# A change to a kernel

A Trainium2 kernel in raw Bass. Each change is traced through the code before it is run; then its result is given, and at the end why.

## The inputs

From the reference program:

~~~python
D_MODEL = 1024
BATCH = 1
SEQ = 1024
DEPTH = 2
CHUNK = 64
EPS = 1e-6
CONV_WIDTH = 3
CONV_DIM = D_MODEL // 2
RET_HEADS = 4
RET_HEAD_DIM = (D_MODEL // 2) // RET_HEADS
RET_DIM = RET_HEADS * RET_HEAD_DIM
ROPE_THETA = 10000.0
SB_HEADS = 8
SB_HEAD_DIM = D_MODEL // SB_HEADS
SB_DIM = SB_HEADS * SB_HEAD_DIM
SB_BLOCK = 128
FFN_MULT_OF = 256
D_FF = -(-8 * D_MODEL // (3 * FFN_MULT_OF)) * FFN_MULT_OF
EVEN_IN = 3 * CONV_DIM + 4 * RET_DIM
N_EVEN = (DEPTH + 1) // 2
N_ODD = DEPTH // 2
kernel_name = 'hybrid_conv_retention_stickbreaking_adaln_trunk'
_drawn_inputs = setup_inputs
def setup_inputs(seed: int = 0) -> dict:
    key = jax.random.key(seed)
    ks = jax.random.split(key, 17)
    def nrm(k, shape, fan_in, mult=1.0):
        return jax.random.normal(k, shape, jnp.float32) * (mult * fan_in ** -0.5)
    def gain(k, shape):
        return 1.0 + 0.02 * jax.random.normal(k, shape, jnp.float32)
    return {
        'x': jax.random.normal(ks[0], (BATCH, SEQ, D_MODEL), jnp.float32),
        'c': jax.random.normal(ks[1], (BATCH, D_MODEL), jnp.float32),
        'ada_w': nrm(ks[2], (DEPTH, D_MODEL, 6 * D_MODEL), D_MODEL, 0.5),
        'ada_b': 0.02 * jax.random.normal(ks[3], (DEPTH, 6 * D_MODEL), jnp.float32),
        'norm_mix_g': gain(ks[4], (DEPTH, D_MODEL)),
        'norm_ffn_g': gain(ks[5], (DEPTH, D_MODEL)),
        'ev_w_in': nrm(ks[6], (N_EVEN, D_MODEL, EVEN_IN), D_MODEL),
        'ev_conv_w': nrm(ks[7], (N_EVEN, CONV_WIDTH, CONV_DIM), CONV_WIDTH),
        'ev_ret_norm_g': gain(ks[8], (N_EVEN, RET_DIM)),
        'ev_w_out': nrm(ks[9], (N_EVEN, CONV_DIM + RET_DIM, D_MODEL), CONV_DIM + RET_DIM),
        'od_w_qkv': nrm(ks[10], (N_ODD, D_MODEL, 3 * SB_DIM), D_MODEL),
        'od_q_norm_g': gain(ks[11], (N_ODD, SB_HEAD_DIM)),
        'od_k_norm_g': gain(ks[12], (N_ODD, SB_HEAD_DIM)),
        'od_w_out': nrm(ks[13], (N_ODD, SB_DIM, D_MODEL), SB_DIM),
        'ffn_w_gate': nrm(ks[14], (DEPTH, D_MODEL, D_FF), D_MODEL),
        'ffn_w_up': nrm(ks[15], (DEPTH, D_MODEL, D_FF), D_MODEL),
        'ffn_w_down': nrm(ks[16], (DEPTH, D_FF, D_MODEL), D_FF),
    }
def setup_inputs(seed=0):
    import zlib
    import numpy as np
    out = dict(_drawn_inputs(seed))
    spreads = {}
    factors = {'norm_mix_g': 4.834,
     'norm_ffn_g': 25.08,
     'ev_ret_norm_g': 64.0,
     'od_q_norm_g': 200.0,
     'od_k_norm_g': 200.0,
     'od_w_qkv': 4.283,
     'od_w_out': 4.28}
    for name, (base, spread) in spreads.items():
        noise = np.random.default_rng([zlib.crc32(name.encode()), seed]).standard_normal(out[name].shape)
        drawn = base * np.exp(spread * noise) if base else spread * noise
        out[name] = __import__('jax').numpy.asarray(drawn.astype(out[name].dtype))
    for name, factor in factors.items():
        out[name] = (out[name] * factor).astype(out[name].dtype)
    return out
~~~

## The kernel

This version passes the check below. Parts that the changes do not touch are left out, as marked.

~~~python
from contextlib import ExitStack
import concourse.bass as bass
from concourse import mybir
F32 = mybir.dt.float32
F32R = mybir.dt.float32r
ALU = mybir.AluOpType
ACT = mybir.ActivationFunctionType
P = 128
T = 1024
D = 1024
KT = D // P
H = 512
# ... lines 13 to 21 left out
EPS = 1e-6
HEAD = 128
# ... lines 24 to 67 left out
RET_MISC = [("v", 0)]
for _u in range(UNITS):
    if _u % 2 == 0:
        RET_MISC += [("k", _u), ("s", _u)]
    if _u + 1 < UNITS:
        RET_MISC += [("v", _u + 1)]
    RET_MISC += [("stat", _u), ("ada", _u)]
# ... lines 75 to 81 left out
PHASES = [
    ("start", 1, dict(step=8, misc=2)),
    ("norm0", 1, dict(misc=2)),
    ("conv", 2, dict(slab=6, step=12, misc=1, ada=4)),
    ("ret", 1, dict(slab=16, step=32, misc=len(RET_MISC), ada=32)),
    ("out0", 1, dict(slab=8, step=16)),
    ("norm1", 1, dict(misc=2)),
    ("ffa0", 1, dict()),
    ("ffb0", 1, dict(slab=22, step=112, misc=10, ada=40)),
    ("norm2", 1, dict(misc=2)),
    ("qkv0", 1, dict(slab=3, step=6, misc=6)),
    ("heads", 3, dict(slab=6, step=12, misc=12)),
    ("head6", 1, dict(slab=3, step=6, misc=6)),
    ("head7", 1, dict()),
    ("out1", 1, dict(slab=8, step=16)),
    ("norm3", 1, dict(misc=2)),
# ... lines 98 to 114 left out
    def at(self, kind, phase, i, k):
        static = self.base[phase].get(kind, 0) + k
        return static, static + i * self.per[phase].get(kind, 0)
def build(nc, a):
# ... lines 119 to 121 left out
    with ExitStack() as ctx:
        sem = lambda name: ctx.enter_context(nc.semaphore(name))
        base = (nc.sbuf_base + 63) // 64 * 64
        KB = 1024
        def at(name, off, shape, dt=F32):
            return nc.alloc_sbuf_tensor_at(name, [P] + shape, dt, offset=base + off)
        XO, HO, WO, RO, QO, CO = 0, 32 * KB, 96 * KB, 144 * KB, 152 * KB, 200 * KB
        xT = at("xT", XO, [KT, T])
# ... lines 130 to 136 left out
        ident, ones_mean, ones_head = consts[:, 0, :], consts[:, 3, :], consts[:, 4, :]
        split_c = at("split_c", CO + 3584, [4, P], F32R)
# ... lines 139 to 160 left out
        f_y_ = at("f_y", XO, [4, T])
        f_sil_ = at("f_sil", XO + 16 * KB, [4, T])
        f_hid_ = at("f_hid", XO, [2, T])
        f_stg_ = at("f_stg", XO + 8 * KB, [2, 2, T], F32R)
# ... lines 165 to 168 left out
        f_first = at("f_first", XO + 16 * KB, [4, T])
# ... lines 170 to 173 left out
        ada_raw = [at(f"ada_raw{n}", QO + (37 + 4 * n) * KB, [KT // ADA_PIECES, ADA_COLS]) for n in range(2)]
        ada_acc = at("ada_acc", QO + 45 * KB, [4, P])
        csb = [at(f"csb{n}", QO + 2 * KB * n, [H]) for n in range(2)]
        zb = at("zb", QO + 4 * KB, [2 + T])
        yb = [at(f"yb{n}", QO + 8 * KB + 64 + 2 * KB * n, [H]) for n in range(2)]
        ob = [at(f"ob{n}", QO + 12 * KB + 64 + 2 * KB * n, [H]) for n in range(2)]
        ob_sp = [[at(f"ob_hi{n}", QO + 16 * KB + 64 + 2 * KB * n, [H], F32R),
                  at(f"ob_lo{n}", QO + 20 * KB + 64 + 2 * KB * n, [H], F32R)] for n in range(2)]
        r_q = [[at(f"r_q{p}{n}", QO + (4 * p + 2 * n) * KB, [H], F32R) for n in range(2)] for p in range(2)]
        r_k = [[at(f"r_k{p}{n}", QO + (8 + 4 * p + 2 * n) * KB, [H], F32R) for n in range(2)] for p in range(2)]
        r_v = [[at(f"r_v{p}{n}", QO + (16 + 4 * p + 2 * n) * KB, [RT, P], F32R) for n in range(2)] for p in range(2)]
        r_kn = [at(f"r_kn{n}", QO + (24 + 2 * n) * KB, [RT, P], F32R) for n in range(2)]
        r_qd = [at(f"r_qd{n}", QO + (28 + 2 * n) * KB, [H], F32R) for n in range(2)]
        q_dec = at("q_dec", QO + 32 * KB, [H])
        r_ol = at("r_ol", QO + 34 * KB, [H], F32R)
        r_s = [at(f"r_s{n}", QO + 36 * KB + 512 * n, [P], F32R) for n in range(2)]
        trig = at("trig", XO, [2, T])
        r_t = at("r_t", XO + 8 * KB, [H])
        r_u = at("r_u", XO + 10 * KB, [H])
        r_vsb = at("r_vsb", XO + 12 * KB, [H])
        decay = at("decay", XO + 16 * KB, [H + 4])
        k_dec = at("k_dec", XO + 18 * KB + 64, [RT])
        sg = [at(f"sg{p}", XO + (20 + 2 * p) * KB, [H]) for p in range(2)]
# ... lines 197 to 202 stand in the diff
        r_oh = at("r_oh", WO + 46 * KB, [H], F32R)
        s_qk = [[[at(f"s_{n}{p}{s}", QO + (24 * p + 8 * m + 4 * s) * KB, [T], F32R)
                  for s in range(2)] for m, n in enumerate("qk")] for p in range(2)]
        s_v = [[at(f"s_v{p}{s}", QO + (24 * p + 16 + 4 * s) * KB, [KT, P], F32R)
                for s in range(2)] for p in range(2)]
        s_z = at("s_z", XO, [2, H])
        s_s32 = at("s_s32", XO + 4 * KB, [H])
        s_w32 = at("s_w32", XO + 6 * KB, [2, H])
        s_e = [at(f"s_e{n}", (XO + 10 * KB, WO + 46 * KB)[n], [H]) for n in range(2)]
        s_s = at("s_s", XO + 12 * KB, [SRING, 2, H], F32R)
        s_w = at("s_w", XO + 24 * KB, [2, 2, H], F32R)
        s_raw = [at("s_raw", WO + 32 * KB, [H]), at("s_raw1", WO + 8 * KB, [H])]
        s_sq = [at("s_sq", WO + 34 * KB, [H]), at("s_sq1", WO + 10 * KB, [H])]
        s_r = [at("s_r", WO + 36 * KB, [H]), at("s_r1", WO + 12 * KB, [H])]
        s_t = at("s_t", WO + 38 * KB, [H])
        s_vsb = at("s_vsb", WO + 40 * KB, [H])
        s_osb = at("s_osb", WO + 42 * KB, [2, H])
        s_osp = [[at(f"s_osp{h}{q}", WO + (8 + 4 * h + 2 * q) * KB, [H], F32R) for q in range(2)] for h in range(NH)]
        w_sp3 = at("w_split3", QO + 8 * KB, [2, 2, D], F32R)
        ada_first = [at(f"ada_first{n}", (WO + 16 * KB, HO + 48 * KB, HO + 32 * KB, WO + 32 * KB)[n], [KT, 4 * P]) for n in range(FIRST_ADA)]
        first_acc = [ada_acc, at("ada_acc1", QO + 20 * KB, [4, P])]
        x_junk = at("x_junk", QO, [D])
        x_col = [at(f"x_col{n}", QO + 22 * KB + 64 * n, [KT]) for n in range(4)]
# ... lines 226 to 229 left out
        psM = ctx.enter_context(nc.psum_tensor("psM", [P, H], F32))
# ... lines 231 to 260 left out
        misc_read = sem("misc_read")
# ... lines 262 to 276 left out
        o_split_hi = sem("o_split_hi")
        o_split_part = sem("o_split_part")
        o_split_lo = sem("o_split_lo")
        o_last = sem("o_last")
        out_done = sem("out_done")
        tap = sem("tap")
        ob_hi = sem("ob_hi")
        ob_lo = sem("ob_lo")
        conv_stored = [sem(f"conv_stored{n}") for n in range(2)]
        trig_in = sem("trig_in")
        decay_in = sem("decay_in")
        k_dec_done = sem("k_dec_done")
        rot = sem("rot")
        qk_hi = sem("qk_hi")
        qk_lo = sem("qk_lo")
        qd_mul = sem("qd_mul")
        qd_hi = sem("qd_hi")
        qd_lo = sem("qd_lo")
        kn_hi = sem("kn_hi")
        kn_lo = sem("kn_lo")
        rs_hi = sem("rs_hi")
        r_vhi = sem("r_vhi")
        r_z = sem("r_z")
# ... lines 300 to 305 stand in the diff
        r_olo = sem("r_olo")
        ret_stored = [sem(f"ret_stored{n}") for n in range(2)]
        m_back = [sem(f"m_back{n}") for n in range(NH)]
        fx_out = sem("fx_out")
        fx_back = [sem(f"fx_back{h}") for h in range(NH)]
        fn_ht = sem("fn_ht")
        fn_hi = sem("fn_hi")
        fb_ready = sem("fb_ready")
        fb22_ready = sem("fb22_ready")
        ft_sum = sem("ft_sum")
        ft_hi = sem("ft_hi")
        ft_ready = {n: sem(f"ft{n}_ready") for n in ("t1", "t2", "t3", "t4")}
        fr_in = [sem(f"fr_in{n}") for n in range(4)]
        fw_sum = sem("fw_sum")
        fw_hi = sem("fw_hi")
        fw_ready = sem("fw_ready")
        fp_done = sem("fp_done")
        fe_p1 = sem("fe_p1")
        fe_sil = sem("fe_sil")
        fe_y1 = sem("fe_y1")
        fe_y2 = sem("fe_y2")
        fe_t22 = sem("fe_t22")
        fe_t12 = sem("fe_t12")
# ... lines 329 to 358 left out
        def step_psum(phase, s):
            return psM[:] if (phase, s) == ("out1", 2) else psG[:, bank(phase, s)]
# ... lines 361 to 365 left out
        def M(phase, i, k):
            return C.at("misc", phase, i, k)[1] + 1
        def norm_misc(norm, h):
            return M(norm, 0, h)
        def RM(kind, u):
            return M("ret", 0, RET_MISC.index((kind, u)))
# ... lines 372 to 379 left out
        def slab_src(phase, i, s):
            if phase == "conv":
                return cols(ev_in, ((1, 2, 0)[s % 3] * CONV + (s // 3) * P) + i * (2 * P))
            if phase == "ret":
                return cols(ev_in, 3 * CONV + (2, 0, 1, 3)[s % 4] * RET_HEADS * HEAD + (s // 4) * P)
# ... lines 385 to 392 left out
            return cols(od_in, (s % 3) * SB_HEADS * HEAD + (first + s // 3) * HEAD + i * (2 * HEAD))
        STREAM = [(n, it, per["slab"]) for n, it, per in PHASES if per.get("slab")]
        WINDOW = {"conv": (6,) * 6, "ret": (6,) * 4 + (4,) * 12, "out0": (4, 4, 4, 4, 5, 6, 7, 8), "ffb0": (6,) * 22,
# ... lines 396 to 398 left out
        def SLOT(phase, s):
# ... lines 400 to 403 left out
            if phase == "ret":
# ... lines 405 to 419 left out
        ADA_AFTER = {"conv": {0: (0,), 1: (1,), 3: (2,), 4: (3,)},
                     "ret": {1: (0, 1), 5: (2, 3), 6: (4,), 7: (5,), 8: (6,), 9: (7, 8, 9, 10, 11), 10: (12,), 11: (13,),
# ... lines 422 to 447 left out
        def out_freed(eng, l, slot):
            phase = f"out{l}"
            eng.wait_ge(gemm_done, G(phase, 0, 8 + OUT_SLOTS[phase].index(slot)))
        def f_at(name):
            return 2 * TURN.index(name)
# ... lines 453 to 462 left out
        def source_wait(eng, l, i, b):
# ... lines 464 to 468 left out
            if name in SUM_OF:
                eng.wait_ge(fw_sum, 8 * f_later(l, i) + SUMS.index((SUM_OF[name], m)) + 1)
# ... lines 471 to 482 left out
        def ada_cols_of(phase, i, g):
            first_group, per = {"conv": (4, 1), "ret": (6, 0), "ffb0": (14, 0)}[phase]
# ... lines 485 to 491 left out
        end_banks = [psZ[:, 0], psZ[:, 1], psO[:], psM[:]]
# ... lines 493 to 500 left out
        def _(sp):
            def ada(phase, i, k):
# ... lines 503 to 507 left out
                l = c // MOD if phase == "ret" else 0
# ... lines 509 to 604 left out
            for phase, iters, P_ in STREAM:
# ... lines 606 to 612 left out
                def body(i):
                    for s in range(P_):
# ... lines 615 to 620 left out
                        for k in ADA_AFTER.get(phase, {}).get(s, ()):
                            ada("ret" if phase == "out0" else phase, i, k)
# ... lines 623 to 637 left out
        def _(pool):
            pool.sem_inc(slab_ready, RAW)
            def o_split(hd, h):
# ... lines 641 to 651 left out
                for q, part in enumerate(parts):
                    pool.wait_ge(o_split_hi, 2 * n + q + 1)
                    got = nc.gpsimd.tensor_tensor(lo[:, part], s_osb[:, h, part], hi[:, part].bitcast(F32), ALU.subtract)
                    got.then_inc((o_last if final else o_split_lo) if q else o_split_part, 1)
            for phase, iters, P_ in STREAM:
                def body(i):
                    for s in range(P_):
# ... lines 659 to 695 left out
                        for q in range(QUARTERS):
                            part = slice(q * D // QUARTERS, (q + 1) * D // QUARTERS)
                            pool.wait_ge(hi_done, QUARTERS * n + (q + 1))
                            lo = nc.gpsimd.tensor_tensor(slot[:, 1, part], raw[:, part], slot[:, 0, part].bitcast(F32), ALU.subtract)
# ... lines 700 to 710 left out
        def _(pe):
# ... lines 712 to 721 left out
            def misc(phase, i, k, mms):
                pe.wait_ge(misc_read, M(phase, i, k) - 1)
                for mm in mms:
                    got = mm()
                got.then_inc(misc_done, 1)
# ... lines 727 to 752 left out
            def ada_group(phase, i):
                def one(g, mk):
                    pieces = C.at("ada", phase, i, ADA_PIECES * (g + 1))[1]
                    pe.wait_ge(ada_step, ADA_FREE + 2 * pieces)
                    misc(phase, i, mk, [lambda k=k: nc.tensor.matmul(
                        psM[:, k:k + 1], ada_acc[:, k], consts[:, 5, 0:1], start=True, stop=True)
                        for k in range(4)])
                return one
            def norm_pe(norm, h):
                g = 2 * int(norm[-1]) + h
                pe.wait_ge(n_add, KT * (g + 1))
                misc(norm, 0, norm_misc(norm, h) - norm_misc(norm, 0), [lambda: nc.tensor.matmul(psM[:], ones_mean, n_sum[:], start=True, stop=True)])
            pe.wait_ge(const_in, 16 * 9)
            misc("start", 0, 0, [lambda: nc.tensor.transpose(psM[:, 0:P], vecA_raw[:], ident)])
            misc("start", 0, 1, [lambda: nc.tensor.transpose(psM[:, 0:26], vecB_raw[0:26, :], consts[0:26, 0, 0:26])])
# ... lines 768 to 772 left out
            def first_cols(n, q):
                pe.wait_ge(ada_first_sum, min(KT * (2 * n + q + 1), FIRST_SUMS))
                for k in range(4):
                    mm = nc.tensor.matmul(psM[:, 4 * n + 8 * q + k:4 * n + 8 * q + k + 1], first_acc[q][:, k], consts[:, 5, 0:1], start=True, stop=True)
                if q:
                    mm.then_inc(misc_done, 1)
            def first_direct():
                pe.wait_ge(ada_first_in[7], 16)
                for k in range(4):
                    for kt in range(4, KT):
                        nc.tensor.matmul(psM[:, 16 + k:17 + k], ada_first[3][:, kt, P * k:P * k + P], c_act[:, kt:kt + 1],
# ... lines 784 to 790 left out
            pe.wait_ge(misc_read, M("norm0", 0, 0) - 1)
# ... lines 792 to 794 left out
            def first_conv():
# ... lines 796 to 818 left out
                pe.wait_ge(misc_read, M("norm0", 0, 1) - 1)
# ... lines 820 to 839 left out
            def ret_piece(u, kind, part):
                i, h = divmod(u, NH)
                s = 4 * u + kind
                proj("ret", 0, s, 4 * i + kind, h, hT, part=part)
                if part == 1 and h == 1:
                    used("ret", 0, s)
            def v_turn(u):
                bank_wait(pe, "ret", 0, 4 * u)
                misc("ret", 0, RET_MISC.index(("v", u)), [lambda j=j: nc.tensor.transpose(
                    psM[:, P * j:P * j + P], r_vsb[:, P * j:P * j + P], ident) for j in range(RT)])
            def k_turn(u):
                pe.wait_ge(rot, 6 * u + 6)
                misc("ret", 0, RET_MISC.index(("k", u)), [lambda j=j: nc.tensor.transpose(
                    psM[:, H - P - P * j:H - P * j], r_t[:, P * j:P * j + P], ident) for j in range(RT)])
            def state(u):
                pe.wait_ge(kn_lo, u // 2 + 1)
                pe.wait_ge(misc_read, RM("v", u))
                misc("ret", 0, RET_MISC.index(("s", u)), [lambda j=j: three(
                    psM[:, 0:P], [q[:, RT - 1 - j, :] for q in r_kn], [q[:, j, :] for q in r_v[u % 2]], j == 0, j == RT - 1)
                    for j in range(RT)])
            def scores(u, t):
                n = RT * u + t
                if t == 0:
                    pe.wait_ge(qk_lo, 2 * u + 2)
                three(psZ[:, n % 2, P * t:], [q[:, P * t:P * t + P] for q in r_k[u % 2]],
                      [q[:, P * t:] for q in r_q[u % 2]], True, True).then_inc(r_z, 1)
            def o_free(u):
                if u:
                    pe.wait_ge(r_ocp, 2 * u - 1)
            def inter(u):
                pe.wait_ge(qd_lo, u // 2 + 1)
                pe.wait_ge(misc_read, RM("s", u - 1))
                o_free(u)
                three(psO[:], [q[:] for q in r_s], [q[:] for q in r_qd], True, False, skip_group_check=True)
            def pv(u, t):
                n = RT * u + t
                pe.wait_ge(r_wst, ONE + 3 * n + 3)
                if t == 0:
                    pe.wait_ge(misc_read, RM("v", u))
                    if u % 2 == 0:
                        o_free(u)
                wt = r_wp[:, n % RPAR]
# ... lines 882 to 890 stand in the diff
                        if k == 0:
                            pe.wait_ge(m_back[h], 32)
                        if k == KT - 1:
                            pe.wait_ge(r_olo, UNITS - 1 + h)
                    else:
                        if k == 0:
                            pe.wait_ge(o_back[h], 32)
                        if k == KT - 1:
                            pe.wait_ge(o_last, h + 1)
                proj(phase, 0, 8 * h + m, m, h, hT, part=part, ready=ready if m == 0 else None, only=only)
            def ret_fill(u, n):
                if u + 1 < UNITS:
                    ret_piece(u + 1, n // 2, n % 2)
                else:
                    out_piece("out0", 0, n // 2, n % 2)
            def ret_phase(u):
                ret_piece(u, 3, 0)
                ret_piece(u, 3, 1)
                scores(u, 0)
                scores(u, 1)
                if u % 2 == 0:
                    k_turn(u)
                ret_fill(u, 0)
                if u % 2:
                    inter(u)
                pv(u, 0)
                scores(u, 2)
                ret_fill(u, 1)
                pv(u, 1)
                scores(u, 3)
                ret_fill(u, 2)
                if u % 2 == 0:
                    state(u)
                pv(u, 2)
                ret_fill(u, 3)
                if u + 1 < UNITS:
# ... lines 927 to 934 stand in the diff
            ret_piece(0, 1, 0)
            ret_piece(0, 1, 1)
            v_turn(0)
            ret_piece(0, 2, 0)
            ret_piece(0, 2, 1)
            for u in range(UNITS):
                ret_phase(u)
            def out_proj(phase, norm, begun=0):
                for h in range(NH):
                    for m in range(KT):
                        if h == 0 and m < begun:
                            continue
                        out_piece(phase, h, m)
                        if h == 1:
                            used(phase, 0, 8 + m, m == KT - 1)
                            if m == STAT:
                                norm_pe(norm, 0)
            def out_turn(e):
                t, k4 = END[e]
                if e >= 4:
                    pe.wait_ge(end_read[e % 4], e // 4)
                for j in range(4):
                    mm = nc.tensor.transpose(end_banks[e % 4][:, P * j:P * j + P], xT[:, 4 * k4 + j, P * t:P * t + P], ident)
                mm.then_inc(end_done, 1)
            def gate_up(l):
# ... lines 960 to 964 left out
                first_banks = [psG[:, 0], psG[:, 1], psG[:, 2], psG[:, 3], psZ[:, 0], psZ[:, 1], psO[:], psM[:]]
# ... lines 966 to 982 left out
                def first_bank_free(e, m):
                    if e < 2:
                        bank_wait(pe, out_phase, 0, 12 + 2 * e + m)
                    elif e == 3:
                        if m:
                            pe.wait_ge(misc_read, norm_misc(norm, 1))
                        elif l == 0:
                            pe.wait_ge(r_ocp, 2 * UNITS)
# ... lines 991 to 1024 left out
            def down(phase, next_norm=None):
# ... lines 1026 to 1030 left out
                for j, pairs in enumerate(DOWN_TURNS):
                    for turn_pass in range(2):
                        h = down_half(j, turn_pass)
                        for m in range(KT):
# ... lines 1035 to 1040 left out
                            for x, pair in enumerate(pairs):
                                slab = DOWN_SLABS.index((pair, m // 4))
# ... lines 1043 to 1053 left out
                            if phase == "ffb0" and s in ADA_COLS_AT:
                                ada_group(phase, 0)(ADA_COLS_AT.index(s), ADA_COLS_AT.index(s))
# ... lines 1056 to 1073 left out
            def qkv_misc(phase, i, off, e, head):
                hd = head[0] + i * head[1]
                s, h, n = qkv_step(phase, e)
                if s < 2:
                    pe.wait_ge(s_raw_cp, 4 * hd + (n + 1))
                    sq = s_sq[qk_pair(phase, n)]
                    misc(phase, i, 2 * off + e, [lambda: nc.tensor.matmul(psM[:], ones_head, sq[:], start=True, stop=True)])
                else:
                    bank_wait(pe, phase, i, 2 * off + e)
                    misc(phase, i, 2 * off + e, [lambda j=j: nc.tensor.transpose(psM[:, P * j:P * j + P], s_vsb[:, P * j:P * j + P], ident)
                                                 for j in range(4)])
            def z_tile(par, hd, t):
# ... lines 1086 to 1096 left out
                if diag:
                    mm = nc.tensor.matmul(zb_[:, c0:c0 + P], split_c[:, 0], split_c[:, 3], start=False, stop=True, skip_group_check=True)
                mm.then_inc(s_zd, 1)
            def cum_tile(hd, t):
# ... lines 1101 to 1103 left out
                for n in range(2):
                    mm = nc.tensor.matmul(zbank[t % ZRING][:, c0:], split_c[:, 1], s_s[:, t % SRING, n, c0:], start=False, stop=n == 1, skip_group_check=True)
                mm.then_inc(s_cum, 1)
            def run_tile(hd, t):
# ... lines 1108 to 1112 left out
                for n in range(2):
                    mm = nc.tensor.matmul(s_run[:, c0:], split_c[:, 2], s_s[:, t % SRING, n, c0:], start=j == 4 * h + 3 and n == 0, stop=n == 1, skip_group_check=True)
                mm.then_inc(s_ones, 1)
            def pv_tile(par, hd, t, wait_v=None):
# ... lines 1117 to 1119 left out
                if t == 0:
                    pe.wait_ge(misc_read, hd * 6 + (C.base["qkv0"]["misc"] + 6))
# ... lines 1122 to 1142 left out
            def head(phase, i, off, hd, hd_next, par):
# ... lines 1144 to 1146 left out
                def stat(t):
                    if t in DONE:
                        qkv_misc(phase, i, off, DONE[t], hd_next)
                for t in range(1, NT):
                    slot(hd, par, t, True, lambda: fill(t), lambda: stat(t))
                slot(hd + 1, 1 - par, 0, False, misc_step=lambda: stat(NT), before=hd)
# ... lines 1153 to 1164 left out
            for k in range(KT):
                first_qkv((3, 4), k)
                if k in (1, 3, 6):
                    first_misc((1, 3, 6).index(k))
# ... lines 1169 to 1199 left out
        def _(act):
# ... lines 1201 to 1215 left out
            def fn(o, i_, f, **kw):
                return nc.scalar.activation(o, i_, f, **kw)
            def load_set(n):
                nc.scalar.add_instruction(mybir.InstLoadActFuncSet(name=nc.get_next_instruction_name(), act_func_set_id=n))
            def norm_hi(norm, h, k):
# ... lines 1221 to 1223 left out
                if which:
                    act.wait_ge(fn_ht, 16 * l + KT * h + k + 1)
                    fn(hT[0][:, h, k], xT[:, k, half(h)], ACT.Identity, bias=sh).then_inc(fn_hi, 1)
                    return
                act.wait_ge(n_ht, e + 1)
                fn(hT[0][:, h, k], n_t[k % 2][:], ACT.Identity, bias=sh).then_inc(n_hi, 1)
            def norm_squares(norm, h, x_wait, tiles_after=lambda m: ()):
                g = 2 * int(norm[-1]) + h
                for k in range(KT):
# ... lines 1233 to 1235 left out
                    fn(n_sq[k % 2][:], xT[:, k, half(h)], ACT.Square).then_inc(n_sqd, 1)
                    for tile in tiles_after(k):
                        norm_hi(norm, 0, tile)
            def norm_root(norm, h):
# ... lines 1240 to 1244 left out
                fn(n_r[:], psM[:], ACT.Ln, bias=EPS).then_inc(n_rs, 1)
                act.wait_ge(n_rs, 2 * g + 1)
                fn(n_r[:], n_r[:], ACT.Exp, scale=-0.5).then_inc(n_rs, 1)
# ... lines 1248 to 1257 left out
            fn(vecA[:], psM[:, 0:P], ACT.Copy).then_inc(misc_read, 1)
            act.wait_ge(misc_done, 2)
            fn(vecB[:], psM[:, 0:26], ACT.Copy).then_inc(misc_read, 1)
            act.wait_ge(misc_read, 2)
            fn(c_e[:], vecB[:, B_C:B_C + KT], ACT.Exp, scale=-1.0).then_inc(c_steps, 1)
            def x_squares(h):
                act.wait_ge(x_nat_in[h], 16)
                for n in range(4 * h, 4 * h + 4):
                    if n:
                        act.wait_ge(x_sq, n)
                    fn(x_junk[:], x_nat[:, n], ACT.Square, accum_out=x_col[0][:, n:n + 1]).then_inc(x_sq, 1)
            def x_column_root(h):
                c = slice(4 * h, 4 * h + 4)
                act.wait_ge(x_sq, 4 * h + 4)
                fn(x_col[1][:, c], x_col[0][:, c], ACT.Ln, scale=1.0 / D, bias=EPS).then_inc(x_rs, 1)
                act.wait_ge(x_rs, 2 * h + 1)
                fn(x_col[1][:, c], x_col[1][:, c], ACT.Exp, scale=-0.5).then_inc(x_rs, 1)
            def x_diagonal(h):
                act.wait_ge(x_newt, 5 * h + 5)
                for j in range(4):
                    fn(x_diag[h][:, j], ident, ACT.Copy, scale=x_col[1][:, 4 * h + j:4 * h + j + 1]).then_inc(x_dg, 1)
# ... lines 1279 to 1330 left out
            def v_copy(u):
                act.wait_ge(gemm_done, G("ret", 0, 4 * u))
                fn(r_vsb[:], psG[:, bank("ret", 4 * u)], ACT.Copy).then_inc(bank_read[bank("ret", 4 * u)], 1)
            def v_high(u):
# ... lines 1335 to 1337 left out
                fn(r_v[u % 2][0][:], psM[:].rearrange("p (j c) -> p j c", c=P), ACT.Copy).then_inc(r_vhi, 1)
            def gate_silu(u):
                act.wait_ge(gemm_done, G("ret", 0, 4 * u + 3))
                fn(sg[u % 2][:], psG[:, bank("ret", 4 * u + 3)], ACT.Silu).then_inc(bank_read[bank("ret", 4 * u + 3)], 1)
# ... lines 1342 to 1363 left out
            def ret_phase(u):
# ... lines 1365 to 1368 left out
                if u + 1 == UNITS:
                    act.wait_ge(qk_lo, 2 * UNITS)
                    x_reload(0)
                load_set(SILU_SET)
                gate_silu(u)
                if u >= UNITS - 2:
                    m_reload(h)
                load_set(LN_EXP_SET)
                if h == 0:
                    act.wait_ge(misc_read, RM("k", u))
                    fn(r_kn[0][:], r_u[:].rearrange("p (j c) -> p j c", c=P), ACT.Copy).then_inc(kn_hi, 1)
                if 0 < u < UNITS - 1:
                    out_low_store(u - 1)
                if u + 1 < UNITS:
                    v_copy(u + 1)
                if h == 0:
                    act.wait_ge(misc_done, RM("s", u))
                    fn(r_s[0][:], psM[:, 0:P], ACT.Copy).then_inc(rs_hi, 1)
                if u + 1 < UNITS:
                    v_high(u + 1)
                act.wait_ge(r_pv, RT * u + RT)
                if u:
                    act.wait_ge(r_on, 2 * u - 1)
# ... lines 1392 to 1401 stand in the diff
                    act.wait_ge(qd_mul, i + 1)
                    fn(r_qd[0][:], r_u[:], ACT.Copy).then_inc(qd_hi, 1)
                elif i + 1 < RET_HEADS:
                    act.wait_ge(r_wst, ONE + 3 * RT * (u + 1))
                    decays(i + 1)
            v_copy(0)
            qk_high(0, 0)
            for h in range(NH):
                act.wait_ge(conv_stored[h], 32 * 4)
            v_high(0)
            for u in range(UNITS):
                ret_phase(u)
            out_high(UNITS - 1)
            act.wait_ge(r_olo, UNITS)
            x_reload(4)
            def gate_up(l, x_wait):
                norm = f"norm{2 * l + 1}"
                def x_spill(h, ks):
                    act.dma_start(x_dram.rearrange("k p t -> p k t")[:, ks, half(h)], xT[:, ks, half(h)]).then_inc(fx_out, 16)
                def w_high(loc):
                    i, b = f_place(loc)
                    if i >= PAIRS:
                        return
                    source_wait(act, l, i, b)
# ... lines 1426 to 1554 left out
            def qkv_first(phase, i, off, e, head):
# ... lines 1556 to 1559 left out
                if m < 2:
# ... lines 1561 to 1568 left out
                    fn(sq[:], raw[:], ACT.Square).then_inc(s_raw_cp, 1)
# ... lines 1570 to 1575 left out
            def qkv_second(phase, i, off, e, par, head):
# ... lines 1577 to 1579 left out
                if m < 2:
                    root = s_r[qk_pair(phase, n)]
                    fn(root[:], psM[:], ACT.Ln, bias=EPS).then_inc(misc_read, 1)
                    act.wait_ge(misc_read, M(phase, i, 2 * off + e))
                    fn(root[:], root[:], ACT.Exp, scale=-0.5).then_inc(s_rs, 1)
                else:
                    fn(s_v[par][0][:, 4 * h:4 * h + 4, :], psM[:].rearrange("p (j c) -> p j c", c=P), ACT.Copy).then_inc(s_vhi, 1)
            def soft(hd, t):
# ... lines 1588 to 1595 left out
                fn(buf, buf, ACT.Exp, scale=-1.0).then_inc(s_act, 1)
                act.wait_ge(s_act, nt * 3 + 2)
                fn(buf, buf, ACT.Ln, bias=1.0).then_inc(s_act, 1)
            def weights(hd, t):
# ... lines 1600 to 1603 left out
                if t in LATER:
# ... lines 1605 to 1607 left out
                    fn(s_e[LATER.index(t) % 2][:, c1:], s_run[:, c1:], ACT.Exp).then_inc(s_er, 1)
# ... lines 1609 to 1681 left out
        def _(dve):
# ... lines 1683 to 1689 left out
            def split(o, i_, hi_sem, hi_n, lo_sem, add=None):
                V.tensor_copy(o[0], i_).then_inc(hi_sem, 1)
                dve.wait_ge(hi_sem, hi_n)
                V.tensor_tensor(o[1], i_, o[0].bitcast(F32), ALU.subtract).then_inc(lo_sem, 1)
# ... lines 1694 to 1705 left out
            def ada_cols(phase, i, mk, c):
                dve.wait_ge(misc_done, M(phase, i, mk))
                at_ = bass.ds(c, 4)
                V.tensor_tensor(mod[:, at_], psM[:, 0:4], vecA[:, at_], ALU.add).then_inc(misc_read, 1)
# ... lines 1710 to 1714 left out
            class Norm:
# ... lines 1716 to 1725 left out
                def newton(self, h):
# ... lines 1727 to 1729 left out
                    V.scalar_tensor_tensor(nt[:], psM[:], EPS, n_r[:], ALU.add, ALU.mult).then_inc(misc_read, 1)
                    dve.wait_ge(misc_read, norm_misc(self.norm, h))
# ... lines 1732 to 1735 left out
                def low(self, h, k):
# ... lines 1737 to 1740 left out
                    if which:
                        dve.wait_ge(fn_hi, 16 * l + KT * h + k + 1)
                        V.scalar_tensor_tensor(lo, xT[:, k, half(h)], sh, hi.bitcast(F32), ALU.add, ALU.subtract).then_inc(fb22_ready if h else fb_ready, 1)
                        return
                    dve.wait_ge(n_hi, e + 1)
                    V.scalar_tensor_tensor(lo, n_t[k % 2][:], sh, hi.bitcast(F32), ALU.add, ALU.subtract).then_inc(h_ready, 1)
# ... lines 1747 to 1775 left out
            V.tensor_copy(split_c[:, 0:3], consts[:, 0:3]).then_inc(c_split, 1)
            V.tensor_copy(split_c[:, 3], consts[:, 6]).then_inc(c_split, 1)
# ... lines 1778 to 1784 left out
            V.tensor_scalar(qg[:, 0:1], vecB[:, B_Q:B_Q + 1], HEAD ** -0.5, None, ALU.mult).then_inc(c_steps, 1)
# ... lines 1786 to 1801 left out
            def x_newton(h):
# ... lines 1803 to 1805 left out
                V.tensor_scalar(v, x_col[0][:, c], 1.0 / D, EPS, ALU.mult, ALU.add).then_inc(x_newt, 1)
# ... lines 1807 to 1814 left out
            def first_mod(n):
                c = 4 * n
                dve.wait_ge(misc_done, M("norm0", 0, n))
                V.tensor_tensor(mod[:, KT + c:KT + c + 4], psM[:, 8 + c:12 + c], vecA[:, KT + c:KT + c + 4], ALU.add).then_inc(first_scale, 1)
                dve.wait_ge(first_scale, n + 1)
                if n:
                    scale = mod[:, KT + c:KT + c + 4]
                    V.tensor_tensor(scale, psM[:, 16:20], scale, ALU.add).then_inc(first_scale, 1)
                    dve.wait_ge(first_scale, 3)
                V.tensor_tensor(mod[:, c:c + 4], psM[:, c:c + 4], vecA[:, c:c + 4], ALU.add).then_inc(misc_read, 1)
# ... lines 1825 to 1827 left out
                dve.wait_ge(misc_read, M("norm0", 0, n))
# ... lines 1829 to 1899 left out
            def rotate(u, m):
                h, r = u % 2, 2 * u + m
                b = bank("ret", 4 * u + 1 + m)
                ps, cs, sn = psG[:, b], trig[:, 0, half(h)], trig[:, 1, half(h)]
                dve.wait_ge(gemm_done, G("ret", 0, 4 * u + 1 + m))
# ... lines 1905 to 1913 left out
                bank_wait(dve, "ret", 0, 4 * u + 1 + m)
                V.tensor_tensor(r_t[:], r_t[:], r_u[:], ALU.add).then_inc(rot, 1)
            def qk_low(u, m):
# ... lines 1917 to 1919 left out
                V.tensor_tensor(lo[:], r_t[:], hi[:].bitcast(F32), ALU.subtract).then_inc(qk_lo, 1)
# ... lines 1921 to 1923 left out
            def q_decayed_low(u):
                dve.wait_ge(qd_hi, u // 2 + 1)
                V.tensor_tensor(r_qd[1][:], r_u[:], r_qd[0][:].bitcast(F32), ALU.subtract).then_inc(qd_lo, 1)
            def k_decayed(u):
                dve.wait_ge(k_dec_done, u // 2 + 1)
                dve.wait_ge(misc_done, RM("k", u))
                V.tensor_tensor(r_u[:].rearrange("p (j c) -> p j c", c=P), psM[:].rearrange("p (j c) -> p j c", c=P),
                                k_dec[:].unsqueeze(2).to_broadcast((P, RT, P)), ALU.mult).then_inc(misc_read, 1)
            def k_decayed_low(u):
                dve.wait_ge(kn_hi, u // 2 + 1)
                V.tensor_tensor(r_kn[1][:], r_u[:].rearrange("p (j c) -> p j c", c=P), r_kn[0][:].bitcast(F32), ALU.subtract).then_inc(kn_lo, 1)
            def state_low(u):
                dve.wait_ge(rs_hi, u // 2 + 1)
                V.tensor_tensor(r_s[1][:], psM[:, 0:P], r_s[0][:].bitcast(F32), ALU.subtract).then_inc(misc_read, 1)
            def v_low(u):
                dve.wait_ge(r_vhi, u + 1)
                V.tensor_tensor(r_v[u % 2][1][:], psM[:].rearrange("p (j c) -> p j c", c=P), r_v[u % 2][0][:].bitcast(F32), ALU.subtract).then_inc(misc_read, 1)
            def weight(u, t):
                n = RT * u + t
                dve.wait_ge(r_z, n + 1)
                dve.wait_ge(r_wst, ONE + 3 * n)
                V.tensor_tensor(r_w32[:, P * t:], psZ[:, n % 2, P * t:], decay[:, 0:H - P * t], ALU.mult).then_inc(r_wst, 1)
                dve.wait_ge(r_wst, ONE + 3 * n + 1)
                if n >= RPAR:
                    dve.wait_ge(r_pv, n - RPAR + 1)
                split([r_wp[:, n % RPAR, q, P * t:] for q in range(2)], r_w32[:, P * t:], r_wst, ONE + 3 * n + 2, r_wst)
            def finish(u):
                i, h = divmod(u, NH)
                dve.wait_ge(r_rs, u + 1)
                dve.wait_ge(r_olo, u)
                V.scalar_tensor_tensor(r_o32[:], r_osb[:], vecB[:, B_RET + i:B_RET + i + 1], r_r[:], ALU.mult, ALU.mult).then_inc(r_on, 1)
                dve.wait_ge(r_on, 2 * u + 1)
                bank_wait(dve, "ret", 0, 4 * u + 3)
                V.tensor_tensor(r_o32[:], r_o32[:], sg[h][:], ALU.mult).then_inc(r_on, 1)
            def out_low(u):
                i, h = divmod(u, NH)
                dve.wait_ge(r_ohi, u + 1)
                if u < UNITS - 2:
                    if u:
                        dve.wait_ge(ret_stored[1 - h], 32 * ((u + 1) // 2))
                    hi, lo = r_oh[:], r_ol[:]
# ... lines 1965 to 1970 stand in the diff
                if h == 0:
                    dve.wait_ge(decay_in, 32 * (i + 1))
                    V.tensor_scalar(k_dec[:], decay[:, P:H + 1:P], HEAD ** 0.5, None, ALU.mult).then_inc(k_dec_done, 1)
                qk_low(u, 1)
                if u:
                    finish(u - 1)
                ada("ret", 0, 4 * u)
                weight(u, 0)
                if u:
                    out_low(u - 1)
                if h == 0:
                    k_decayed(u)
                weight(u, 1)
                if h == 0:
                    k_decayed_low(u)
                weight(u, 2)
                ada("ret", 0, 4 * u + 1)
                weight(u, 3)
                if h == 0:
                    state_low(u)
                ada("ret", 0, 4 * u + 2)
                if u + 1 < UNITS:
                    v_low(u + 1)
# ... lines 1994 to 1999 stand in the diff
                    if h == 0:
                        q_decayed_low(u + 1)
                ada_cols("ret", 0, RET_MISC.index(("ada", u)), ada_cols_of("ret", 0, u))
            rotate(0, 0)
            v_low(0)
            qk_low(0, 0)
            for u in range(UNITS - 1):
                ret_phase(u)
            def out_step(phase, s):
                l = int(phase[-1])
                h, m = divmod(s, KT)
                b = bank(phase, s)
                if s in (0, 4):
                    dve.wait_ge(x_back[s // 4], 16 * (l + 1))
                g1 = l * MOD + 2 * KT + m
                dve.wait_ge(gemm_done, G(phase, 0, s))
                V.scalar_tensor_tensor(xT[:, m, half(h)], step_psum(phase, s), mod[:, g1:g1 + 1], xT[:, m, half(h)], ALU.mult, ALU.add).then_inc(bank_read[b], 1)
            def w_low(l, loc):
                i, b = f_place(loc)
                if i >= PAIRS:
                    return
                slot, src = f_w[:, loc % WRING], f_source(i, b)
                dve.wait_ge(fw_hi, LAYER_BLOCKS * l + loc + 1)
                V.tensor_tensor(slot[:, 1], src, slot[:, 0].bitcast(F32), ALU.subtract).then_inc(fw_ready, 1)
            def w_sum(l, i, n):
# ... lines 2025 to 2032 left out
                elif name == "s3":
                    dve.wait_ge(fr_in[m], 16 * (g + 1))
                    sum_ = V.tensor_tensor(a21, a21, a11, ALU.subtract)
                elif name == "s2":
                    dve.wait_ge(fw_sum, before + SUMS.index(("s1", m)) + 1)
                    dve.wait_ge(fw_ready, f_block(l, i, m) + 1)
                    sum_ = V.tensor_tensor(a11, s1, a11, ALU.subtract)
                else:
                    dve.wait_ge(fw_sum, before + SUMS.index(("s2", m)) + 1)
                    dve.wait_ge(fw_ready, f_block(l, i, 2 + m) + 1)
                    sum_ = V.tensor_tensor(a12, a12, a11, ALU.subtract)
                sum_.then_inc(fw_sum, 1)
            def out_dve(phase, norm, begun=0):
# ... lines 2046 to 2060 left out
                def t_sum(name, k):
                    if name == "t1":
                        dve.wait_ge(fb22_ready, KT * l + k + 1)
                        sum_ = V.tensor_tensor(n12[k], n12[k], n11[k], ALU.subtract)
                    elif name == "t2":
                        dve.wait_ge(ft_sum, 16 * l + k + 1)
                        sum_ = V.scalar_tensor_tensor(f_t2[:, k], n22[k], sh[4 + k], n12[k], ALU.add, ALU.subtract)
                    elif name == "t3":
                        dve.wait_ge(ft_sum, 16 * l + 4 + k + 1)
                        sum_ = V.scalar_tensor_tensor(n11[k], n11[k], sh[k], f_t2[:, k], ALU.add, ALU.subtract)
                    else:
                        sum_ = V.scalar_tensor_tensor(n21[k], n21[k], sh[4 + k], f_t2[:, k], ALU.add, ALU.subtract)
                    sum_.then_inc(ft_sum, 1)
                def t_low(name, k):
# ... lines 2075 to 2079 left out
                    V.tensor_tensor(lo, src, hi.bitcast(F32), ALU.subtract).then_inc(ft_ready[name], 1)
                def first_hidden(e):
# ... lines 2082 to 2086 left out
                    V.tensor_tensor(first_hid, first_sil, (psG[:, 1], psG[:, 3], psZ[:, 1], psM[:])[e], ALU.mult).then_inc(fe_hid, 1)
                def first_low(e):
                    dve.wait_ge(fe_hi, 4 * f_turn(l, 0) + e + 1)
                    V.tensor_tensor(first_stg[:, 1], first_hid, first_stg[:, 0].bitcast(F32), ALU.subtract).then_inc(fe_lo, 1)
# ... lines 2091 to 2140 left out
            def gate_up_dve(l):
# ... lines 2142 to 2151 left out
                def hid_low(i, e):
                    dve.wait_ge(fe_hi, 4 * f_turn(l, i) + e + 1)
                    V.tensor_tensor(f_stg[e % 2][1], f_hid[e % 2], f_stg[e % 2][0].bitcast(F32), ALU.subtract).then_inc(fe_lo, 1)
# ... lines 2155 to 2195 left out
            def down_dve(phase, norm=None, gains=None):
                l = int(phase[-1])
                for j in range(len(DOWN_TURNS)):
                    final = j == len(DOWN_TURNS) - 1
                    for turn_pass in range(2):
# ... lines 2201 to 2206 left out
                        for m in range(KT):
# ... lines 2208 to 2214 left out
                            if norm and s in ADA_COLS_AT:
                                group = ADA_COLS_AT.index(s)
                                ada_cols(phase, 0, group, ada_cols_of(phase, 0, group))
                            if norm and s in ADA_AT:
                                ada(phase, 0, ADA_AT.index(s))
# ... lines 2220 to 2224 left out
                                        norm.add(0, KT - 2)
                                        norm.add(0, KT - 1)
                                    if m == 1:
                                        gains()
                                        norm.newton(0)
                                    for k in FINAL_TILES.get(m, ()):
                                        norm.h_tile(0, k)
                        if norm and final and h == 1:
                            norm.add(h, KT - 2)
                            norm.add(h, KT - 1)
                            norm.h_tile(0, KT - 1)
                            dve.wait_ge(h_ready, KT * norm.q + KT - 1)
                            norm.newton(1)
            u = UNITS - 1
            rotate(u, 1)
            qk_low(u, 1)
            finish(u - 1)
            ada("ret", 0, 4 * u)
            weight(u, 0)
            out_low(u - 1)
            weight(u, 1)
            ada("ret", 0, 4 * u + 1)
            weight(u, 2)
# ... lines 2248 to 2253 stand in the diff
            out_low(u)
            ada_cols("ret", 0, RET_MISC.index(("ada", u)), ada_cols_of("ret", 0, u))
            dve.wait_ge(misc_read, C.base["norm1"]["misc"])
            mod_gain(0, 1, 3)
            out_dve("out0", Norm("norm1"), 2)
            def gains():
                dve.wait_ge(misc_read, C.base["norm2"]["misc"])
                mod_gain(1, 0, 4)
                mod_gain(1, 1, 5)
            gate_up_dve(0)
            norm2 = Norm("norm2")
            down_dve("ffb0", norm2, gains)
            def qkv_dve(phase, i, off, e, par, head):
                hd = head[0] + i * head[1]
                m, h, n = qkv_step(phase, e)
                if m < 2:
                    n0 = hd * 12 + 3 * n
                    dve.wait_ge(s_rs, hd * 4 + (n + 1))
                    dve.wait_ge(s_qk3, n0)
                    gain = qg[:, 0:1] if m == 0 else vecB[:, B_K:B_K + 1]
                    pair = qk_pair(phase, n)
                    V.scalar_tensor_tensor(s_t[:], s_raw[pair][:], gain, s_r[pair][:], ALU.mult, ALU.mult).then_inc(s_qk3, 1)
                    dve.wait_ge(s_qk3, n0 + 1)
                    split([q[:, half(h)] for q in s_qk[par][m]], s_t[:], s_qk3, n0 + 2, s_qk3)
                else:
                    dve.wait_ge(s_vhi, hd * 2 + (h + 1))
                    vv = slice(4 * h, 4 * h + 4)
                    V.tensor_tensor(s_v[par][1][:, vv], psM[:].rearrange("p (j c) -> p j c", c=P), s_v[par][0][:, vv].bitcast(F32), ALU.subtract).then_inc(misc_read, 1)
            def softplus(hd, t):
# ... lines 2283 to 2297 left out
                V.tensor_tensor(s_s[:, t % SRING, 1, c0:], s_s32[:, c0:], s_s[:, t % SRING, 0, c0:].bitcast(F32), ALU.subtract).then_inc(s_sp, 1)
            def wsplit(hd, t):
# ... lines 2300 to 2304 left out
                if t in LATER:
# ... lines 2306 to 2308 left out
                    V.tensor_tensor(w32, w32, s_e[LATER.index(t) % 2][:, c1:], ALU.mult).then_inc(s_wm, 1)
# ... lines 2310 to 2356 left out
def shape_constants():
# ... lines 2358 to 2365 left out
    consts[:, 4] = 1 / HEAD
    consts[:, 5] = 1
    consts[:, 6] = np.where(i[:, None] >= i[None, :], f(-1e30), f(0))
    inv = f(1) / (f(10000.0) ** (np.arange(0, HEAD, 2, dtype=f) / f(HEAD)))
# ... lines 2370 to 2375 left out
    decay = np.where(seen, np.exp(np.abs(u - j) * log_g[:, None, None]), 0) * HEAD ** -0.5
# ... lines 2377 to 2389 left out
~~~

## The check

Each version is built for the chip and then run in the instruction-level simulator with its race detector on. The run must end, and the outputs must be finite and agree with the reference within bounds. A version can fail by a data race, a semaphore race, a deadlock, NaN or inf, wrong values, a read of memory that it has not written, or a refusal by the build. The simulator fills memory that was never written with NaN and refuses most reads of bytes that still belong to an earlier tile. The race detector takes semaphore waits and drains, with what follows from them, as order. Queue order serves between TensorE's matmuls and transposes, except in the row-tile case below; on another engine it does not order a compute instruction's write after an earlier compute instruction's read, whatever the distance. It also counts as data races, when nothing orders them, two engines on one PSUM bank and 32-partition quadrant, reads included; two matmuls from different row tiles of one tiling mode into one bank and quadrant; and two Pool instructions in which different Q7 cores both read or both write the same 16 partitions, the cores being counted from each operand's start partition. A wait on an engine's compute instruction covers its earlier compute instructions. Most reads of SBUF or PSUM bytes last written under another tensor's name are refused, padding included.

## Change 1, to the kernel above

~~~diff
--- before.py
+++ after.py
@@ -197,6 +197,8 @@
         r_w32 = at("r_w32", XO + 24 * KB, [H])
         r_osb = at("r_osb", XO + 26 * KB, [H])
         r_osq = at("r_osq", XO + 28 * KB, [H])
+        r_osql = at("r_osql", XO + 28 * KB, [H], F32R)
+        r_osqh = at("r_osqh", XO + 14 * KB, [H], F32R)
         r_r = at("r_r", XO + 30 * KB, [H])
         r_wp = at("r_wp", WO + 32 * KB, [RPAR, 2, H], F32R)
         r_o32 = at("r_o32", WO + 44 * KB, [H])
@@ -300,6 +302,8 @@
         r_wst = sem("r_wst")
         r_pv = sem("r_pv")
         r_ocp = sem("r_ocp")
+        r_osqh_in = sem("r_osqh_in")
+        r_osql_in = sem("r_osql_in")
         r_rs = sem("r_rs")
         r_on = sem("r_on")
         r_ohi = sem("r_ohi")
@@ -882,9 +886,10 @@
                 three(psO[:, P * t:], [q[:, t, :] for q in r_v[u % 2]], [wt[:, q, P * t:] for q in range(2)],
                       t == 0 and u % 2 == 0, t == RT - 1, skip_group_check=True).then_inc(r_pv, 1)
             def ret_stat(u):
-                pe.wait_ge(r_ocp, 2 * u + 2)
-                misc("ret", 0, RET_MISC.index(("stat", u)), [lambda: nc.tensor.matmul(
-                    psM[:], ones_head, r_osq[:], start=True, stop=True)])
+                pe.wait_ge(r_osql_in, u + 1)
+                misc("ret", 0, RET_MISC.index(("stat", u)), [
+                    lambda: nc.tensor.matmul(psM[:], split_c[:, 2], r_osqh[:], start=True, stop=False),
+                    lambda: nc.tensor.matmul(psM[:], split_c[:, 2], r_osql[:], start=False, stop=True)])
             def out_piece(phase, h, m, part=None, only=None):
                 def ready(k):
                     if phase == "out0":
@@ -927,8 +932,8 @@
                     v_turn(u + 1)
                 pv(u, 3)
                 ret_fill(u, 4)
+                ret_fill(u, 5)
                 ret_stat(u)
-                ret_fill(u, 5)
                 ada_group("ret", 0)(u, RET_MISC.index(("ada", u)))
             ret_piece(0, 0, 0)
             ret_piece(0, 0, 1)
@@ -1392,10 +1397,11 @@
                 fn(r_osb[:], psO[:], ACT.Copy).then_inc(r_ocp, 1)
                 act.wait_ge(r_ocp, 2 * u + 1)
                 fn(r_osq[:], r_osb[:], ACT.Square).then_inc(r_ocp, 1)
+                fn(r_osqh[:], r_osb[:], ACT.Square).then_inc(r_osqh_in, 1)
                 if u + 1 < UNITS:
                     qk_high(u + 1, 0)
                 act.wait_ge(misc_done, RM("stat", u))
-                fn(r_r[:], psM[:], ACT.Ln, bias=EPS).then_inc(misc_read, 1)
+                fn(r_r[:], psM[:], ACT.Ln, scale=-1.0 / HEAD, bias=EPS).then_inc(misc_read, 1)
                 act.wait_ge(misc_read, RM("stat", u))
                 fn(r_r[:], r_r[:], ACT.Exp, scale=-0.5).then_inc(r_rs, 1)
                 if h == 0:
@@ -1965,6 +1971,9 @@
                 else:
                     hi, lo = hT[0][:, h, KT - 1], hT[1][:, h, KT - 1]
                 V.tensor_tensor(lo, r_o32[:], hi.bitcast(F32), ALU.subtract).then_inc(r_olo, 1)
+            def square_low(u):
+                dve.wait_ge(r_osqh_in, u + 1)
+                V.tensor_tensor(r_osql[:], r_osq[:], r_osqh[:].bitcast(F32), ALU.subtract).then_inc(r_osql_in, 1)
             def ret_phase(u):
                 i, h = divmod(u, NH)
                 rotate(u, 1)
@@ -1994,6 +2003,7 @@
                     rotate(u + 1, 0)
                     if h == 0:
                         q_decayed(u + 1)
+                square_low(u)
                 ada("ret", 0, 4 * u + 3)
                 if u + 1 < UNITS:
                     qk_low(u + 1, 0)
@@ -2248,6 +2258,7 @@
             ada("ret", 0, 4 * u + 2)
             weight(u, 3)
             ada("ret", 0, 4 * u + 3)
+            square_low(u)
             out_step("out0", 0)
             out_step("out0", 1)
             finish(u)
~~~

### Trace

Step 1. The diff in order.
- Addresses: `r_osql` at XO+28 KB, the bytes of `r_osq`, in F32R. `r_osqh` at XO+14 KB, 2 KB, in F32R.
- Semaphores: `r_osqh_in` and `r_osql_in` are new.
- PE `ret_stat`: the wait on `r_ocp` 2u+2 becomes `r_osql_in` u+1. One fp32 matmul becomes two F32R matmuls with `split_c[:, 2]` into psM.
- PE `ret_phase`: `ret_fill(u, 5)` now precedes `ret_stat(u)`.
- ACT: a second Square writes `r_osqh`; the Ln takes scale -1/HEAD.
- DVE: `square_low(u)` is defined, called after `rotate(u + 1, 0)`/`q_decayed` for u = 0..6, and after `ada(..., 4u+3)` for u = 7.

Step 2. `r_osql` over `r_osq`. ACT writes `r_osq`, then `r_osqh`, whose increment DVE awaits with `dve.wait_ge(r_osqh_in, u + 1)`. A wait on an ACT compute instruction covers its earlier compute instructions, so `r_osq` is complete. DVE reads it under the name `r_osq` and writes the same addresses under `r_osql`, element for element. PE reads `r_osql` after `r_osql_in` u+1. For u = 1, ACT rewrites `r_osq` after `act.wait_ge(misc_done, RM("stat", 0))`, which follows PE's reads. Names and order hold.

Step 3. Does the next `r_osb` write race with the added read? The read by the second Square of unit u feeds `r_osqh_in`, then `r_osql_in`, then misc_done stat(u), which ACT awaits before unit u+1. That chain closes it.

Step 4. Matmul operands. Both are F32R, the output is 512 fp32 in one bank, and flags are start on the first and stop on the second. The Trainium skill's PSUM page says `first_mm` clears the bank's bits and the next matmul adds, so hi and lo sum. Is `split_c` written before the read? DVE wrote it at the start, and `r_osql_in` comes from a later DVE instruction, so the wait covers it.

Step 5. Sign and size of `consts[:, 2]`. Its definition is left out. `run_tile` multiplies softplus parts by it, and ACT takes `s_run[:, c1:], ACT.Exp` as a decay factor on weights. That use calls for all -1. Then psM = -sum, and scale -1/128 gives the mean. Nothing printed contradicts this.

Step 6. Removed wait on `r_ocp` 2u+2. psO reuse relies on `o_free`, which awaits 2u-1, and `first_bank_free` awaits 2*UNITS. ACT still raises `r_ocp` twice per unit, to 16 in all for eight units. The counts agree.

Step 7. Could `square_low` deadlock? For u = 0 it needs ACT past `r_pv` 4, hence pv(0,3), hence weight(0,3), which DVE issued earlier. `rotate(1, 0)` needs fill 3, which is before pv(0,3) on PE. Fills 4 and 5 come after pv(0,3), so they cannot hold it. A middle unit, u = 3, needs `r_pv` 16 and `r_on` 5; `finish(2)` is earlier on DVE. For u = 7, `ada(31)` precedes `square_low(7)`; PE's `ada_group(7)`, directly after the stat, needs that piece anyway, and fill 5 now lies before both. Fill 5 there is `out_piece("out0", 0, 2, 1)`; as a k == KT-1 step it may ask for `r_olo` 7, raised by `out_low(6)` before weight(7,1). No cycle appears in the printed lines.

Step 8. psM turn order stays v(u+1), stat(u), ada(u), matching RET_MISC, and `misc` awaits the previous reader each time.

Step 9. Who else owns XO+14..16 KB? Within retention, `trig` takes 0..8, `r_t` 8..10, `r_u` 10..12, `r_vsb` 12..14 and `decay` starts at 16, so the gap is free for u = 0..6. But `xT = at("xT", XO, [KT, T])` has 4 KB tiles: tile 3 is 12..16 KB, and its half 1 is exactly 14..16 KB. When does xT come back?

Step 10. On ACT in the last unit: `if u + 1 == UNITS:` `act.wait_ge(qk_lo, 2 * UNITS)` `x_reload(0)`. `x_reload(4)` follows only after `act.wait_ge(r_olo, UNITS)`. `out_step` awaits `x_back[s // 4]` at s = 0 and s = 4, by 16 each, so each reload is one DMA covering four tiles. The body of `x_reload` is left out; this pairing gives `x_reload(0)` tiles 0..3, XO..XO+16 KB. The gate fits too: qk_lo 16 means `trig` and `r_t` are finished, while `decay`, `sg`, `r_w32`, `r_osb`, `r_osq` and `r_r` all lie in tiles 4..7 and are protected until `r_olo` 8.

Step 11. Run u = 7. ACT passes qk_lo 16 and issues the reload. It then does `gate_silu`, awaits `r_pv` 32, copies psO, writes `r_osq`, and writes `r_osqh` at 14..16 KB. Is there a wait on the reload before that write? ACT's printed lines wait on `gemm_done`, `r_pv`, `r_on` and `r_ocp`. The first printed wait on `x_back` is DVE's in `out_step("out0", 0)`, after `square_low(7)`. PE reaches pv(7,3) without xT. `m_reload` and its `m_back` are separate semaphores. So the DMA write of xT tile 3 and ACT's write of `r_osqh(7)` touch the same 2 KB with no order, and DVE's and PE's reads of `r_osqh(7)` are unordered against that DMA as well.

Step 12. Consequences. If the DMA lands first, x of tile 3, half 1 is overwritten by squares, and `out_step("out0", 11)` would read xT bytes last written under `r_osqh`. If it lands late, the square is lost. Both come after the conflicting write.

Step 13. Weighing. Aliasing, numerics and queue positions close. The buffer at XO+14 KB is safe for seven units and collides with the reload in the eighth, on every schedule. The conflict of writes is met before the foreign-name read of xT. The forecast is a data race between `x_reload(0)`'s DMA and ACT's `r_osqh` Square at u = 7.

Verdict before the run: it fails with a data race (chance of passing: 5 in 100).

### Result

The version failed with a data race.

~~~text
RaceCondition: Single-core race (core 0)
WRITE(r_osqh_153) without proper synchronization with prior op WRITE(xT_49) that updates x_back0 to 16, but this WRITE only waited on x_back0 >= 0. The prior op is SDMA packets on HWDGE queue of Activation (qActDynamicHW) engines 0,1,2,3,4,5,6,7,8,9,10,11,12,13,14,15 (#49 on engine 0).
Prior Instruction I-15202 : ACT DMACopy wait:S[qk_lo]>=16 out=[dt.float32@xT_49_set:[[8192, 128], [1024, 4], [1, 1024]]] in=[dt.float32@x_spill_set:[[1024, 128], [131072, 4], [1, 1024]]] queue=qActDynamicHW mode=Copy oob_is_err=True cce_op=AluOpType.bypass single_packet=False ant_dge_precooked=True  update:S[x_back0]+=16
Current Instruction I-15216 : ACT Activation out=[dt.float32r@r_osqh_153_set:[[512, 128], [1, 512]]] in=[dt.float32@r_osb_150_set:[[512, 128], [1, 512]], 0, 1, 0] func=ActivationFunctionType.Square  update:S[r_osqh_in]++1
~~~

## Trying a fix

Step 11 found this fault: I-15202 is `x_reload(0)`, whose only printed wait is `qk_lo` 16, and I-15216 writes `r_osqh` having waited for `x_back0` >= 0. The repair moves `r_osqh` onto `r_r`, in tile 7, dead from `finish(u - 1)` until the Ln.

~~~diff
--- before.py
+++ after.py
@@ -199,5 +199,5 @@
         r_osq = at("r_osq", XO + 28 * KB, [H])
         r_osql = at("r_osql", XO + 28 * KB, [H], F32R)
-        r_osqh = at("r_osqh", XO + 14 * KB, [H], F32R)
+        r_osqh = at("r_osqh", XO + 30 * KB, [H], F32R)
         r_r = at("r_r", XO + 30 * KB, [H])
         r_wp = at("r_wp", WO + 32 * KB, [RPAR, 2, H], F32R)
~~~

ACT writes `r_osqh(u)` only after `r_on` 2u-1, hence after the last read of the old `r_r`. The Ln overwrites it after `misc_done` of stat(u), which follows the PE and DVE reads. `x_reload(4)` waits for `r_olo` 8. Two risks remain: the first write, now earlier over old `xT` tile 7, half 1, whose release is not printed, and the left-out value of `consts[:, 2]`. Both look likely to hold. Chance of passing: 87 in 100.

The patched version passed the check.

The pass confirms that `r_osqh` at XO+30 KB cures the fault: `x_reload(0)` no longer reaches those bytes, and no wait was added and no part of the change given up. The first unit skips the `r_on` wait; there the forecast leans on an unprinted release of old `xT` bytes, and the run reported no race over it. The patched version was not run on a chip.

## Why change 1 failed

A DMA issued from ACT's own queue is ordered against ACT's compute by that queue only in its issue; the Trainium skill's DMA page gives the completion semaphore as the ordering. Before the change, the retention buffers that outlive qk_lo 16 stayed out of the first 16 KB.

A chip could give wrong values (not run): if the reload lands first, squares replace x and `out_step("out0", 11)` uses them; if it lands after the Square and before the last read of `r_osqh`, x corrupts the square.

The trace in hindsight. The forecast was right, by the true cause. Steps 9 to 11 decided it.

Step 7 is false where it says fill 5 "may ask for `r_olo` 7". That piece has m = 2, and `ready=ready if m == 0 else None` passes it no wait; its no-cycle finding stands.

Step 10 inferred four tiles from a left-out body; the DMA's printed output pattern confirms it. Step 5 inferred -1 for `consts[:, 2]`, whose definition is not printed, from its use; the patched version's pass, with the same -1/HEAD scale, supports it. The foreign-name read in step 12 is absent from the patched version.

To carry over. When a new scratch buffer goes into a gap of an overlaid region, compare its last use with the first DMA that refills those bytes, including the peeled or conditional last iteration. That DMA must be issued only after a wait or an explicit drain that covers the last use by a compute instruction, even when the same engine issues it. A wait on the DMA's semaphore before the use would order the two writes, but the use would then overwrite the refilled data, so it serves only where that data is no longer needed.
